# Moving the query and key squares of the attention head groups from VectorE to ScalarE, with their own semaphore and a separate key-square buffer

A Trainium2 kernel in raw Bass, reviewed for correctness before it was run.

## The reference

~~~python
import math
import jax, jax.numpy as jnp
from jax import lax
import numpy as np
D_MODEL = 2048
BATCH = 1
SEQ = 256
DEPTH = 2
CHUNK = 64
N_A = max(1, DEPTH // 2)
N_B = DEPTH - N_A
EPS = 1e-6
PLE_DIM = 256
D_FF = 4 * D_MODEL
SSM_EXPAND = 2
D_INNER = SSM_EXPAND * D_MODEL
SSM_HEADDIM = 64
SSM_HEADS = D_INNER // SSM_HEADDIM
SSM_GROUPS = 8
SSM_STATE = 128
CONV_W = 4
GN = SSM_GROUPS * SSM_STATE
CONV_DIM = D_INNER + 2 * GN
IN_PROJ_DIM = D_INNER + CONV_DIM + SSM_HEADS
MLA_HEADS = 16
QK_NOPE = 128
QK_ROPE = 64
QK_HEAD = QK_NOPE + QK_ROPE
V_HEAD = 128
Q_LORA = 512
KV_LORA = 512
ROPE_THETA = 10000.0
Q_BLOCK = 128
kernel_name = 'yoco_mamba2_mla_hybrid'
def rmsnorm(x, g):
    xf = x.astype(jnp.float32)
    y = xf * lax.rsqrt(jnp.mean(xf * xf, axis=-1, keepdims=True) + EPS)
    return (y * g.astype(jnp.float32)).astype(x.dtype)
def rope(x, positions):
    half = x.shape[-1] // 2
    freqs = ROPE_THETA ** (-jnp.arange(half, dtype=jnp.float32) / half)
    ang = positions.astype(jnp.float32)[..., None] * freqs
    ang = ang.reshape(ang.shape[:2] + (1,) * (x.ndim - 3) + (half,))
    cos, sin = jnp.cos(ang), jnp.sin(ang)
    xf = x.astype(jnp.float32)
    x1, x2 = xf[..., :half], xf[..., half:]
    return jnp.concatenate([x1 * cos - x2 * sin, x2 * cos + x1 * sin], axis=-1).astype(x.dtype)
def causal_depthwise_conv(u, w, b):
    out = lax.conv_general_dilated(
        u, w[:, None, :].astype(u.dtype), window_strides=(1,), padding=[(CONV_W - 1, 0)],
        dimension_numbers=('NWC', 'WIO', 'NWC'), feature_group_count=u.shape[-1])
    return out + b.astype(u.dtype)
def ssd_chunked_scan(x, a, bm, cm):
    bsz, s, h, p = x.shape
    g, n = bm.shape[-2:]
    hg = h // g
    nc = s // CHUNK
    x = x.reshape(bsz, nc, CHUNK, g, hg, p)
    a = a.reshape(bsz, nc, CHUNK, g, hg).transpose(0, 1, 3, 4, 2)
    bm = bm.reshape(bsz, nc, CHUNK, g, n)
    cm = cm.reshape(bsz, nc, CHUNK, g, n)
    a_cs = jnp.cumsum(a, axis=-1)
    causal = jnp.tril(jnp.ones((CHUNK, CHUNK), dtype=bool))
    seg = a_cs[..., :, None] - a_cs[..., None, :]
    decay = jnp.exp(jnp.where(causal, seg, -jnp.inf))
    cb = jnp.einsum('bclgn,bcsgn->bcgls', cm, bm)
    y_diag = jnp.einsum('bcgls,bcghls,bcsghp->bclghp', cb, decay, x)
    decay_states = jnp.exp(a_cs[..., -1:] - a_cs)
    states = jnp.einsum('bclgn,bcghl,bclghp->bcghpn', bm, decay_states, x)
    chunk_decay = jnp.exp(a_cs[..., -1])
    def step(carry, inp):
        st, dec = inp
        return carry * dec[..., None, None] + st, carry
    init = jnp.zeros((bsz, g, hg, p, n), dtype=x.dtype)
    _, prev_states = lax.scan(step, init, (jnp.moveaxis(states, 1, 0), jnp.moveaxis(chunk_decay, 1, 0)))
    prev_states = jnp.moveaxis(prev_states, 0, 1)
    y_off = jnp.einsum('bclgn,bcghpn,bcghl->bclghp', cm, prev_states, jnp.exp(a_cs))
    return (y_diag + y_off).reshape(bsz, s, h, p)
def mamba2_mixer(hn, w_in, conv_w, conv_b, dt_bias, a_log, d_skip, norm_g, w_out):
    bsz, s, _ = hn.shape
    zxbcdt = hn @ w_in
    z = zxbcdt[..., :D_INNER]
    xbc = zxbcdt[..., D_INNER:D_INNER + CONV_DIM]
    dt = zxbcdt[..., D_INNER + CONV_DIM:]
    xbc = jax.nn.silu(causal_depthwise_conv(xbc, conv_w, conv_b))
    xs = xbc[..., :D_INNER].reshape(bsz, s, SSM_HEADS, SSM_HEADDIM).astype(jnp.float32)
    bm = xbc[..., D_INNER:D_INNER + GN].reshape(bsz, s, SSM_GROUPS, SSM_STATE).astype(jnp.float32)
    cm = xbc[..., D_INNER + GN:].reshape(bsz, s, SSM_GROUPS, SSM_STATE).astype(jnp.float32)
    dt = jax.nn.softplus(dt.astype(jnp.float32) + dt_bias.astype(jnp.float32))
    a = -jnp.exp(a_log.astype(jnp.float32))
    y = ssd_chunked_scan(xs * dt[..., None], dt * a, bm, cm)
    y = y + d_skip.astype(jnp.float32)[:, None] * xs
    y = y.reshape(bsz, s, D_INNER) * jax.nn.silu(z.astype(jnp.float32))
    y = rmsnorm(y.reshape(bsz, s, SSM_GROUPS, D_INNER // SSM_GROUPS),
                norm_g.reshape(SSM_GROUPS, D_INNER // SSM_GROUPS)).reshape(bsz, s, D_INNER)
    return y.astype(hn.dtype) @ w_out
def mla_shared_kv(h, kv_in_norm, w_dkv, ckv_norm, w_kr, w_uk, w_uv, k_nope_norm, k_rope_norm, positions):
    bsz, s, _ = h.shape
    hn = rmsnorm(h, kv_in_norm)
    c_kv = rmsnorm(hn @ w_dkv, ckv_norm)
    k_rope = rope(rmsnorm(hn @ w_kr, k_rope_norm), positions)
    k_nope = rmsnorm((c_kv @ w_uk).reshape(bsz, s, MLA_HEADS, QK_NOPE), k_nope_norm)
    v = (c_kv @ w_uv).reshape(bsz, s, MLA_HEADS, V_HEAD)
    return k_nope, k_rope, v
def chunk_causal_attention(q_nope, q_rope, k_nope, k_rope, v):
    bsz, s, h, _ = q_nope.shape
    nb = s // Q_BLOCK
    scale = QK_HEAD ** -0.5
    qn = jnp.moveaxis(q_nope.reshape(bsz, nb, Q_BLOCK, h, QK_NOPE), 1, 0)
    qr = jnp.moveaxis(q_rope.reshape(bsz, nb, Q_BLOCK, h, QK_ROPE), 1, 0)
    key_chunk = jnp.arange(s) // CHUNK
    def one_block(args):
        i, qn_b, qr_b = args
        sc = (jnp.einsum('bqhd,bkhd->bhqk', qn_b, k_nope)
              + jnp.einsum('bqhr,bkr->bhqk', qr_b, k_rope)).astype(jnp.float32) * scale
        q_chunk = (i * Q_BLOCK + jnp.arange(Q_BLOCK)) // CHUNK
        mask = key_chunk[None, :] <= q_chunk[:, None]
        probs = jax.nn.softmax(jnp.where(mask, sc, -jnp.inf), axis=-1)
        return jnp.einsum('bhqk,bkhd->bqhd', probs.astype(v.dtype), v)
    out = lax.map(one_block, (jnp.arange(nb), qn, qr))
    return jnp.moveaxis(out, 0, 1).reshape(bsz, s, h * V_HEAD)
def mla_mixer(hn, w_dq, cq_norm, w_uq, q_nope_norm, q_rope_norm, w_o, k_nope, k_rope, v, positions):
    bsz, s, _ = hn.shape
    c_q = rmsnorm(hn @ w_dq, cq_norm)
    q = (c_q @ w_uq).reshape(bsz, s, MLA_HEADS, QK_HEAD)
    q_nope = rmsnorm(q[..., :QK_NOPE], q_nope_norm)
    q_rope = rope(rmsnorm(q[..., QK_NOPE:], q_rope_norm), positions)
    return chunk_causal_attention(q_nope, q_rope, k_nope, k_rope, v) @ w_o
def sq_relu_mlp(hn, w1, w2):
    return jnp.square(jax.nn.relu(hn @ w1)) @ w2
def per_layer_input(h, p_i, g, w_gate, w_proj):
    gate = jax.nn.sigmoid(rmsnorm(h, g) @ w_gate)
    return h + gate * (p_i @ w_proj)
def setup_inputs(seed: int = 0) -> dict:
    key = jax.random.key(seed)
    keys = list(jax.random.split(key, 48))
    f32 = jnp.float32
    def nk():
        return keys.pop()
    def nrm(shape, fan_in, scale=1.0):
        return jax.random.normal(nk(), shape, f32) * (scale * fan_in ** -0.5)
    def gain(shape):
        return 1.0 + 0.05 * jax.random.normal(nk(), shape, f32)
    out_s = (2.0 * DEPTH) ** -0.5
    x = jax.random.normal(nk(), (BATCH, SEQ, D_MODEL), f32)
    p = jax.random.normal(nk(), (DEPTH, BATCH, SEQ, PLE_DIM), f32)
    positions = jnp.tile(jnp.arange(SEQ, dtype=jnp.int32)[None, :], (BATCH, 1))
    dt = jnp.exp(jax.random.uniform(nk(), (N_A, SSM_HEADS), f32, math.log(1e-3), math.log(1e-1)))
    return {
        'x': x,
        'p': p,
        'positions': positions,
        'ln_mix': gain((DEPTH, D_MODEL)),
        'ln_mlp': gain((DEPTH, D_MODEL)),
        'mlp_w1': nrm((DEPTH, D_MODEL, D_FF), D_MODEL),
        'mlp_w2': nrm((DEPTH, D_FF, D_MODEL), D_FF, out_s),
        'ple_norm': gain((DEPTH, D_MODEL)),
        'ple_gate_w': nrm((DEPTH, D_MODEL, D_MODEL), D_MODEL),
        'ple_proj_w': nrm((DEPTH, PLE_DIM, D_MODEL), PLE_DIM, out_s),
        'ssm_in_w': nrm((N_A, D_MODEL, IN_PROJ_DIM), D_MODEL),
        'ssm_conv_w': nrm((N_A, CONV_W, CONV_DIM), CONV_W),
        'ssm_conv_b': 0.02 * jax.random.normal(nk(), (N_A, CONV_DIM), f32),
        'ssm_dt_bias': dt + jnp.log(-jnp.expm1(-dt)),
        'ssm_a_log': jnp.log(jax.random.uniform(nk(), (N_A, SSM_HEADS), f32, 1.0, 16.0)),
        'ssm_d': gain((N_A, SSM_HEADS)),
        'ssm_norm': gain((N_A, D_INNER)),
        'ssm_out_w': nrm((N_A, D_INNER, D_MODEL), D_INNER, out_s),
        'kv_in_norm': gain((D_MODEL,)),
        'w_dkv': nrm((D_MODEL, KV_LORA), D_MODEL),
        'ckv_norm': gain((KV_LORA,)),
        'w_kr': nrm((D_MODEL, QK_ROPE), D_MODEL),
        'w_uk': nrm((KV_LORA, MLA_HEADS * QK_NOPE), KV_LORA),
        'w_uv': nrm((KV_LORA, MLA_HEADS * V_HEAD), KV_LORA),
        'k_nope_norm': gain((QK_NOPE,)),
        'k_rope_norm': gain((QK_ROPE,)),
        'w_dq': nrm((N_B, D_MODEL, Q_LORA), D_MODEL),
        'cq_norm': gain((N_B, Q_LORA)),
        'w_uq': nrm((N_B, Q_LORA, MLA_HEADS * QK_HEAD), Q_LORA),
        'q_nope_norm': gain((N_B, QK_NOPE)),
        'q_rope_norm': gain((N_B, QK_ROPE)),
        'mla_out_w': nrm((N_B, MLA_HEADS * V_HEAD, D_MODEL), MLA_HEADS * V_HEAD, out_s),
    }
def reference(x, p, positions, ln_mix, ln_mlp, mlp_w1, mlp_w2, ple_norm, ple_gate_w, ple_proj_w,
              ssm_in_w, ssm_conv_w, ssm_conv_b, ssm_dt_bias, ssm_a_log, ssm_d, ssm_norm, ssm_out_w,
              kv_in_norm, w_dkv, ckv_norm, w_kr, w_uk, w_uv, k_nope_norm, k_rope_norm,
              w_dq, cq_norm, w_uq, q_nope_norm, q_rope_norm, mla_out_w):
    h = x
    shared = None
    for i in range(DEPTH):
        hn = rmsnorm(h, ln_mix[i])
        if i < N_A:
            j = i
            h = h + mamba2_mixer(hn, ssm_in_w[j], ssm_conv_w[j], ssm_conv_b[j], ssm_dt_bias[j],
                                 ssm_a_log[j], ssm_d[j], ssm_norm[j], ssm_out_w[j])
        else:
            j = i - N_A
            if shared is None:
                shared = mla_shared_kv(h, kv_in_norm, w_dkv, ckv_norm, w_kr, w_uk, w_uv,
                                       k_nope_norm, k_rope_norm, positions)
            k_nope, k_rope, v = shared
            h = h + mla_mixer(hn, w_dq[j], cq_norm[j], w_uq[j], q_nope_norm[j], q_rope_norm[j],
                              mla_out_w[j], k_nope, k_rope, v, positions)
        h = h + sq_relu_mlp(rmsnorm(h, ln_mlp[i]), mlp_w1[i], mlp_w2[i])
        h = per_layer_input(h, p[i], ple_norm[i], ple_gate_w[i], ple_proj_w[i])
    return h
_drawn_inputs = setup_inputs
def setup_inputs(seed=0):
    import zlib
    import numpy as np
    out = dict(_drawn_inputs(seed))
    spreads = {}
    factors = {'ple_norm': 8.0,
     'ssm_conv_b': 4.566,
     'ssm_d': 3.398,
     'kv_in_norm': 8.0,
     'ckv_norm': 8.0,
     'k_nope_norm': 8.0,
     'k_rope_norm': 8.0,
     'cq_norm': 8.0,
     'q_nope_norm': 8.0,
     'q_rope_norm': 8.0}
    for name, (base, spread) in spreads.items():
        noise = np.random.default_rng([zlib.crc32(name.encode()), seed]).standard_normal(out[name].shape)
        drawn = base * np.exp(spread * noise) if base else spread * noise
        out[name] = __import__('jax').numpy.asarray(drawn.astype(out[name].dtype))
    for name, factor in factors.items():
        out[name] = (out[name] * factor).astype(out[name].dtype)
    return out
~~~

## The kernel before

This version passed the check below.

Parts that the change does not touch are left out, as marked.

~~~python
import math
from contextlib import ExitStack, contextmanager
import numpy as np
import concourse.bass as bass
from concourse import mybir
F32, F32R, BF16, I32 = mybir.dt.float32, mybir.dt.float32r, mybir.dt.bfloat16, mybir.dt.int32
ALU, ACT, AX = mybir.AluOpType, mybir.ActivationFunctionType, mybir.AxisListType
P = 128
TOK, NT = 256, 2
D = 2048
KT = D // P
D_FF = 4 * D
PLE = 256
EPS = 1e-6
D_INNER, HEADS, HDIM, GROUPS, STATE, CONV_W = 2 * D, 64, 64, 8, 128, 4
GW = D_INNER // GROUPS
GH = HEADS // GROUPS
GN = GROUPS * STATE
CONV_TILES = (D_INNER + 2 * GN) // P
COL_Z, COL_X, COL_B = 0, D_INNER, 2 * D_INNER
COL_DT = 2 * D_INNER + 2 * GN
MH, NOPE, ROPE, VH, LORA = 16, 128, 64, 128, 512
QH = NOPE + ROPE
HALF = ROPE // 2
QUADS, QUAD = 4, 4
THETA = 10000.0
SCALE = float(QH) ** -0.5
NB = D // 512
RAW, SPL = 8, 4
MASKED = -1e30
TINY = 1e-30
CHUNK = 64
SCRATCH = 8960
Q2 = QUAD * QH - 512
STAT = 80
PI_IN = 3.1415925
HADDS = 2 * (4 * NB + NB) + (GROUPS + 1) * NB
V_MIX, V_MLP, V_PLE, V_KVIN, V_CKV, V_CQ, V_KN, V_QN = 0, 32, 64, 96, 112, 116, 120, 121
V_CONV = 128
V_SSM = 384
DT, DA, NCS, WGT, SKIP = 0, 2, 4, 6, 8
class Walk:
# ... lines 43 to 48 left out
    def tick(self, name):
        k = self.k.get(name, 0)
        self.k[name] = k + 1
        return k
    def now(self, name, less=0):
        return self.at(name, self.k.get(name, 0) - less)
    def skip(self, name, n=1):
        self.k[name] = self.k.get(name, 0) + n
    @contextmanager
    def rounds(self, count, per):
        start, held = dict(self.k), dict(self.busy)
        with self.eng.Fori(0, count) as i:
            self.i, self.per = i, per
            yield i
        for name in set(per) | set(self.k):
            met, one = self.k.get(name, 0) - start.get(name, 0), per.get(name.rstrip("'"), 0)
            assert met in (0, one), (name, met, one)
            self.k[name] = start.get(name, 0) + count * one
        for banks, (name, k) in self.busy.items():
            if held.get(banks) == (name, k):
                continue
            assert (name, k) == (held[banks][0], held[banks][1] + per[name]), (banks, name, k, held[banks])
            self.busy[banks] = name, k + (count - 1) * per[name]
        self.i, self.per = None, {}
MLP_ROUND = {"G": 64, "act": 4, "ahi": 4, "Tu": 4, "r": 4, "sq": 4, "hadd": 4, "dv": 0, "ac": 0}
SSD_ROUND = {"G": 24, "hadd": 4, "act": 1, "ahi": 1, "gp": 1, "gc": 1, "Tb": 1, "xd": 1, "seg": 2, "ex": 2,
             "Tcb": 1, "off": 1, "mm": 1, "Ty": 1, "yg": 1, "ys": 1, "yr": 1, "yn": 1, "Tyt": 1, "tm": 1,
             "xr": 1, "sz": 1, "Tc": 1, "c0": 1, "cv": 1, "si": 1, "dv": 5, "ac": 0}
QUAD_ROUND = {"G": 8, "ev": 4, "st": 2, "qrs": 2, "qn": 1, "kn": 1, "qrot": 1, "Tq": 3, "qt": 3, "sc": 4, "mx": 4, "pe": 4,
              "pn": 4, "Tpt": 4, "ptc": 4, "To": 4, "ahi": 4, "act": 4, "dv": 10, "ac": 0}
def trunk_kernel(nc, x, p, positions, ln_mix, ln_mlp, mlp_w1, mlp_w2, ple_norm, ple_gate_w, ple_proj_w,
                 ssm_in_w, ssm_conv_w, ssm_conv_b, ssm_dt_bias, ssm_a_log, ssm_d, ssm_norm, ssm_out_w,
                 kv_in_norm, w_dkv, ckv_norm, w_kr, w_uk, w_uv, k_nope_norm, k_rope_norm,
                 w_dq, cq_norm, w_uq, q_nope_norm, q_rope_norm, mla_out_w, out):
    ctx = ExitStack()
    with ctx:
        def sb(name, shape, dt=F32):
            return ctx.enter_context(nc.sbuf_tensor(name, shape, dt))
        def sem(name):
            return ctx.enter_context(nc.semaphore(name))
        NH = NT * QUAD
        h = sb("h", [P, NT, D])
        xa = sb("xa_hi", [P, KT, TOK], F32R), sb("xa_lo", [P, KT, TOK], F32R)
        ya = sb("ya_hi", [P, KT, TOK], F32R), sb("ya_lo", [P, KT, TOK], F32R)
        raw = sb("raw", [P, RAW, 2, 512])
        w_hi, w_lo = sb("w_hi", [P, SPL, 2, 512], F32R), sb("w_lo", [P, SPL, 2, 512], F32R)
        pt = sb("pt_hi", [P, 2, TOK], F32R), sb("pt_lo", [P, 2, TOK], F32R)
        ident, upper = sb("ident", [P, P]), sb("upper", [P, P])
        identb, maskb = sb("identb", [P, P], BF16), sb("maskb", [P, P], BF16)
        amask = sb("amask", [P, 3 * P], BF16)
        vt = sb("vt", [P, 4 * P])
        bc = sb("bc", [P, 5, 64])
        hq = sb("hq", [P, 10, HEADS])
        cos, sin = sb("cos", [P, NT, HALF]), sb("sin", [P, NT, HALF])
        ssq, rstd = sb("ssq", [P, 6, NT, NB]), sb("rstd", [P, 6, NT])
        power = sb("power", [P, 6, 16])
        r_sb, sq_sb, tmp = sb("r_sb", [P, NT, 512]), sb("sq_sb", [P, NT, 512]), sb("tmp", [P, 4, TOK])
# ... lines 106 to 109 left out
        at = [0]
        def part(*shape):
            n, a = math.prod(shape), at[0]
            at[0] += n
# ... lines 114 to 119 left out
            return v
        bct = part(2, GROUPS, TOK)
        late = at[0]
        dec = [part(GH, P), part(GH, P)]
        xdt = part(NT, GH, HDIM)
        sz = part(NT, 512)
        bg, cbo = part(2, TOK), part(P)
        hqg, gng, gcv, ysum, yroot = part(10, GH), part(4), part(5, 4), part(NT), part(NT)
        xs_t = r_sb[:, :, :].rearrange("p t n -> p (t n)").rearrange("p (a b) -> p a b", a=4)
        y4 = sq_sb[:, :, :].rearrange("p t (h d) -> p t h d", h=GH)
        xw = tmp[:, 0:2, :].rearrange("p a b -> p (a b)").rearrange("p (a b) -> p a b", a=GH)
        carried = tmp[:, 2:4, :].rearrange("p a b -> p (a b)").rearrange("p (a b) -> p a b", a=GH)
        at[0] = 0
        vrows, pos_f, freq = part(4, P), part(NT), part(HALF)
        ang, turns = part(NT, HALF), part(NT, HALF)
        at[0] = late
        pad = [part(NT, HEADS) for _ in range(4)]
        at[0] = 0
        prj, p_sb = part(NT, D), part(NT, PLE)
        at[0] = 0
        qf, sqf = part(NT, QUAD * QH), part(NT, QUAD * QH)
        q8, sq8 = (v.rearrange("p t n -> p (t n)").rearrange("p (n d) -> p n d", d=QH) for v in (qf, sqf))
        ktm, vtm = part(NT, 512), part(NT, 512)
        k_t, q_t = (v[:, :, :].rearrange("p t n -> p (t n)").rearrange("p (a b) -> p a b", a=QUAD)
                    for v in (r_sb, sq_sb))
        qr_t = tmp[:, :, :]
        qrp, kr_t = part(NT * QUAD, P), part(TOK)
        prob = [part(3 * P), part(3 * P)]
        prob_t = part(3 * P)
        kr_tm, krp = part(NT, ROPE), part(NT, P)
        bank = [ctx.enter_context(nc.psum_tensor(f"acc{n}", [P, 512], F32)) for n in range(4)]
        acc = {"A": bank[0:2], "B": bank[2:4]}
        tp = ctx.enter_context(nc.psum_tensor("tp", [P, 4, TOK], F32))
        mid = [ctx.enter_context(nc.psum_tensor(f"mid{n}", [P, 512], F32)) for n in range(2)]
        tflat = tp[:, :, :].rearrange("p a b -> p (a b)")
        ttok = tflat.rearrange("p (t n) -> p t n", t=NT)
        tbank = tflat[:, 0:512]
        s_raw = [sem(f"loaded{n}") for n in range(RAW)]
        S = {n: sem(n) for n in (
            "hi",
            "lo",
            "used",
            "ahi",
            "act",
            "tm",
            "Th",
            "Tu",
            "Tp",
            "r",
            "sq",
            "hadd",
            "sums",
            "rs",
            "dv", "ac", "po",
            "setup", "vec", "loads", "xin", "pin", "Tv", "vt", "rope_arg", "rope",
            "dt_x", "dt_e", "dt_u", "dt_ln", "dt_a", "Tcs", "dt_w", "dt_exp",
            "xr",
            "Tc",
            "gc",
            "c0",
            "cv",
            "si",
            "gp",
            "Tb",
            "xd",
            "seg",
            "ex",
            "Tcb",
            "off",
            "mm",
            "Ty",
            "sz",
            "yg",
            "ys",
            "yr",
            "yn",
            "Tyt",
            "pj",
            "gs",
            "outd",
            "ev",
            "csq",
            "crs",
            "cn",
            "Tkr",
            "krt",
            "st", "qrs",
            "qn", "kn",
            "qrot",
            "Tq", "qt",
            "sc",
            "mx",
            "pe",
            "pn",
            "Tpt", "ptc",
            "To")}
        block = ctx.enter_context(nc.Block())
        taps_t = vt[:, V_CONV:V_CONV + 5 * CONV_TILES].rearrange("p (k c) -> p k c", k=CONV_W + 1)
        in_w, out_w = ssm_in_w[0], ssm_out_w[0]
        def c512(start):
            return slice(start, start + 512)
        def row_tiles(weight):
            return weight.rearrange("(r p) n -> p r n", p=P)
        def narrow(v):
            return v.rearrange("p k n -> p (k n)").rearrange("p (k n) -> p k n", n=64)
        @block.sync
        def _(sp):
            w = Walk(sp)
            def load(view, dst=lambda v: v):
                g = w.tick("G")
                if g >= RAW:
                    sp.wait_ge(S["lo"], w.at("G", g - RAW + 1))
                sp.dma_start(dst(raw[:, g % RAW]), view).then_inc(s_raw[g % RAW], 16)
            def unit(weight, cols, r0=0):
# ... lines 234 to 286 left out
            heads(0)
            with w.rounds(QUADS - 1, QUAD_ROUND) as i:
                heads(i + 1)
            v = row_tiles(mla_out_w[0])
# ... lines 291 to 299 left out
        def _(pool):
            w = Walk(pool)
            def own(ins):
                ins.then_inc(S["po"], 1)
                w.tick("po")
                pool.wait_ge(S["po"], w.now("po"))
            values = (-0.5, EPS, 1.0 / D, 1.0 / LORA, 1.0 / NOPE, 1.0 / ROPE)
            for n, v in enumerate(values):
                pool.memset(power[:, n], v)
            pool.memset(upper[:, :], 1.0)
# ... lines 310 to 312 left out
            pool.memset(amask[:, :], 0.0)
            for n in range(HALF):
                pool.memset(freq[:, n:n + 1], float(np.float32(THETA) ** np.float32(-n / HALF)))
            own(pool.memset(vrows, 0.0))
            pool.affine_select(out=ident[:, :], in_=ident[:, :], compare_op=ALU.not_equal, fill=1.0,
# ... lines 318 to 343 left out
            rows(V_SSM, row128(ssm_norm[0]))
            def root(src, n, dst):
                m = dst.shape[1]
                own(pool.tensor_tensor(dst, src, power[:, values.index(1.0 / n), 0:m], ALU.mult))
                own(pool.tensor_tensor(dst, dst, power[:, 1, 0:m], ALU.add))
                return pool.tensor_tensor(dst, dst, power[:, 0, 0:m], ALU.pow)
# ... lines 350 to 375 left out
            root(small[:, 4:6], ROPE, small[:, 10:12]).then_inc(S["crs"], 1)
            q4 = qf.rearrange("p t (n d) -> p t n d", d=QH)
            qrp4 = qrp.rearrange("p (t n) d -> p t n d", t=NT)
            spread = lambda v: v[:, :, :].unsqueeze(2).to_broadcast([P, NT, QUAD, HALF])
            with w.rounds(QUADS, {"po": 10}) as i:
                pool.wait_ge(S["st"], 2 * i + 1)
                root(small[:, 16:24], NOPE, small[:, 48:56]).then_inc(S["qrs"], 1)
                own(root(small[:, 32:40], ROPE, small[:, 64:72]))
                pool.wait_ge(S["st"], 2 * i + 2)
                root(small[:, 24:32], NOPE, small[:, 56:64]).then_inc(S["qrs"], 1)
                qr = q8[:, :, NOPE:QH]
                own(pool.tensor_tensor(qr, qr, small[:, 64:72].unsqueeze(2).to_broadcast([P, NH, ROPE]), ALU.mult))
                own(pool.tensor_tensor(qr, qr, bc[:, 3].unsqueeze(1).to_broadcast([P, NH, ROPE]), ALU.mult))
                a, b = q4[:, :, :, NOPE:NOPE + HALF], q4[:, :, :, NOPE + HALF:QH]
                pool.tensor_tensor(qrp4[:, :, :, 0:HALF], a, spread(cos), ALU.mult)
                pool.tensor_tensor(qrp4[:, :, :, HALF:ROPE], b, spread(cos), ALU.mult)
                pool.tensor_tensor(b, b, spread(sin), ALU.mult)
                own(pool.tensor_tensor(a, a, spread(sin), ALU.mult))
                pool.tensor_tensor(qrp4[:, :, :, 0:HALF], qrp4[:, :, :, 0:HALF], b, ALU.subtract)
                pool.tensor_tensor(qrp4[:, :, :, HALF:ROPE], qrp4[:, :, :, HALF:ROPE], a, ALU.add)\
                    .then_inc(S["qrot"], 1)
            for n in (4, 5):
                stream_root(n)
# ... lines 399 to 404 left out
        def _(act):
            w = Walk(act)
            def own(ins):
                ins.then_inc(S["ac"], 1)
                w.tick("ac")
                act.wait_ge(S["ac"], w.now("ac"))
            def split(cols=512):
                g = w.tick("G")
# ... lines 413 to 423 left out
            def take(dst, pair, signal, func=ACT.Copy, n=None, late=0, root=None):
# ... lines 425 to 431 left out
                return job
            def act_hi(dst, src=None, event=None):
                def job(before=None):
                    name = event or "tm"
                    act.wait_ge(S[name], w.at(name, w.tick(name) + 1))
                    w.tick("ahi")
                    act.activation(dst, tmp[:, :, :] if src is None else src, ACT.Copy)\
                        .then_inc(S["ahi"], 1)
                return job
            def squares(src, dst, signal):
                if "junk" in w.busy:
                    name, k = w.busy["junk"]
# ... lines 444 to 541 left out
            unit({3: [gate_z], 6: [decays(0)]})
            w.skip("hadd", 4)
            unit({0: [cb_between], 1: [decays(1)], 3: [y_sums, act_hi(tiles(ya, 0))],
                  7: [sums(1, 0), act_hi(tiles(xa, 0))]})
            def mlp(layer, pp, first):
                n = 1 + 3 * layer
                src = tp[:, :, :]
                def middle(pair, j):
                    return {3: [take(lambda t: r_sb[:, t], pair, "r", ACT.Relu, n)],
                            5: [act_hi(tiles(ya, j), src, "Tu")]}
                unit(first)
                act.wait_ge(S["rs"], n + 1)
# ... lines 554 to 596 left out
            def take_c(dst, pair, col, late=0):
                def job(before):
                    act.wait_ge(S["rs"], 4)
                    take(dst, pair, "ev", n=3, late=late)(before)
                    act.wait_ge(S["ev"], w.now("ev"))
                    squares(dst, lambda t: small[:, col + t:col + t + 1], "csq")
                return job
# ... lines 604 to 610 left out
            take_c(lambda t: sq_sb[:, t], "A", 2)(start)
            split()
            split(Q2)
            take_c(lambda t: kr_tm[:, t], "B", 4, late=1)(start)
            split(Q2)
            act_hi(tiles(xa, 1))()
            def copied(dst, gain):
                act.wait_ge(S["Tq"], w.at("Tq", w.tick("Tq") + 1))
                w.tick("qt")
                act.activation(dst, tp[:, :, :], ACT.Copy, scale=gain).then_inc(S["qt"], 1)
            def exps(j):
                act.wait_ge(S["mx"], w.at("mx", w.tick("mx") + 1))
                b = STAT + 8 * (j % 2)
                act.activation(prob[j % 2][:, 0:P], mid[j % 2][:, 0:P], ACT.Exp, scale=SCALE,
                               bias=small[:, b + 2:b + 3], accum_out=small[:, b + 4:b + 5])
                w.tick("pe")
                act.activation(prob[j % 2][:, P:3 * P], mid[j % 2][:, P:3 * P], ACT.Exp, scale=SCALE,
                               bias=small[:, b + 3:b + 4], accum_out=small[:, b + 5:b + 6])\
                    .then_inc(S["pe"], 1)
            def prob_copy():
                act.wait_ge(S["Tpt"], w.at("Tpt", w.tick("Tpt") + 1))
                w.tick("ptc")
                act.activation(prob_t, tflat[:, 0:3 * P], ACT.Copy).then_inc(S["ptc"], 1)
            def take_heads(start):
                jobs = (take(lambda t: qf[:, t, 0:512], "A", "ev", late=2),
                        take(lambda t: qf[:, t, 512:512 + Q2], "B", "ev", late=4),
                        take(lambda t: ktm[:, t], "A", "ev", late=6), take(lambda t: vtm[:, t], "B", "ev", late=8))
                return [lambda job=job: job(start) for job in jobs]
            def attend(i, beside):
                def out_hi(j):
                    head = slice(i * QUAD + j, i * QUAD + j + 1) if isinstance(i, int) else \
                        bass.ds(i * QUAD + j, 1)
                    act_hi(ya[0][:, head], tflat[:, 512:512 + TOK], "To")()
                steps = (lambda: copied(q_t, vt[:, V_QN:V_QN + 1]), lambda: copied(qr_t, 1.0),
                         lambda: copied(k_t, vt[:, V_KN:V_KN + 1]),
                         lambda: exps(0), lambda: exps(1), prob_copy, lambda: out_hi(0),
                         prob_copy, lambda: exps(2), lambda: out_hi(1),
                         prob_copy, lambda: exps(3), lambda: out_hi(2), prob_copy, lambda: out_hi(3))
                for n, step in enumerate(steps):
                    for job in beside.get(n, ()):
                        job()
                    step()
            qa, qb, keys, values = take_heads(start + 1)
            qa()
            split()
            split()
            qb()
            act.wait_ge(S["Tkr"], 1)
            act.activation(kr_t, tflat[:, 0:TOK], ACT.Copy).then_inc(S["krt"], 1)
            split()
            split()
            keys()
            values()
            split()
            split()
            short_split = lambda: split(Q2)
            with w.rounds(QUADS - 1, QUAD_ROUND) as i:
                qa, qb, keys, values = take_heads(w.k["G"] - 2)
                attend(i, {2: [short_split], 3: [short_split, split, qa], 4: [split], 5: [qb, split],
                           6: [keys], 9: [split], 12: [split], 14: [split]})
                values()
            attend(QUADS - 1, {1: [split], 2: [split], 3: [split], 4: [split], 5: [split],
                               7: [split], 8: [split], 10: [split], 11: [split], 13: [split]})
# ... lines 674 to 679 left out
        def _(dve):
            w = Walk(dve)
            def own(ins):
                ins.then_inc(S["dv"], 1)
                w.tick("dv")
                dve.wait_ge(S["dv"], w.now("dv"))
            def on(event, n=None):
                dve.wait_ge(S[event], w.at(event, w.tick(event) + 1))
            def signal(ins, event):
# ... lines 689 to 701 left out
            def tiles(dst, blk):
                return dst[0][:, 4 * blk:4 * blk + 4], dst[1][:, 4 * blk:4 * blk + 4]
            def lo(dst, src=None):
                def job(before=None):
                    on("ahi")
                    signal(dve.tensor_tensor(dst[1], tmp[:, :, :] if src is None else src,
                                             dst[0].bitcast(F32), ALU.subtract), "act")
                return job
            def gain(col, event="Th"):
                def job(before=None):
                    on(event)
                    g = gng if col is None else vt[:, col:col + 4]
                    signal(dve.tensor_tensor(tmp[:, :, :], tp[:, :, :],
                                             g.unsqueeze(2).to_broadcast([P, 4, TOK]), ALU.mult), "tm")
                return job
            def add(pair, blk, late=0):
# ... lines 718 to 723 left out
                return job
            on("Tv")
            dve.tensor_copy(vt[:, :], tbank).then_inc(S["vt"], 1)
            for blk in range(NB):
# ... lines 728 to 774 left out
            def conv_taps(taps, lags):
                def job(before=None):
                    if lags[0] == 1:
                        on("c0")
                    for d in lags:
                        for j in range(4):
# ... lines 781 to 793 left out
            def x_dt(before=None):
                on("gp")
                on("Tb")
                for t in range(NT):
                    v = ttok[:, t].rearrange("p (h d) -> p h d", h=GH)
# ... lines 799 to 802 left out
            def decay_cb(b):
                def job(before=None):
                    on("ex")
                    if b == 0:
                        on("off")
                    v = tflat[:, 2 * P * b:2 * P * b + P].unsqueeze(1).to_broadcast([P, GH, P])
                    last = dve.tensor_tensor(dec[b], v, dec[b], ALU.mult)
# ... lines 810 to 812 left out
            def y_gate(before=None):
                on("Ty")
                dve.tensor_tensor(carried, tbank.rearrange("p (h d) -> p h d", h=GH),
                                  heads(carried, WGT + 1), ALU.mult)
# ... lines 817 to 819 left out
                own(dve.tensor_tensor(y4[:, 1], y4[:, 1], carried, ALU.add))
                on("sz")
                signal(dve.tensor_tensor(sq_sb[:, :, :], sq_sb[:, :, :], sz, ALU.mult), "yg")
            def y_norm(before=None):
                on("yr")
                for t in range(NT):
                    last = dve.tensor_scalar(sq_sb[:, t], sq_sb[:, t], yroot[:, t:t + 1], None, ALU.mult)
# ... lines 827 to 850 left out
            def mlp(layer, pp, first):
                def middle(pair, j):
                    def square(before):
                        on("r")
                        signal(dve.tensor_tensor(sq_sb[:, :, :], r_sb[:, :, :], r_sb[:, :, :], ALU.mult), "sq")
                    return {3: [square], 5: [lo(tiles(ya, j), tp[:, :, :])]}
# ... lines 857 to 869 left out
            def gates(layer, pp):
                def gated(j):
                    def job(before):
                        on("gs")
                        if j == 0:
                            dve.wait_ge(S["pj"], 4 * layer + 4)
# ... lines 876 to 902 left out
            def normal_cq(before):
                normalised(r_sb, 6, 1).then_inc(S["cn"], 1)
            jobs = {n: [kv(n // 2) if n % 2 == 0 else lo(tiles(xa, n // 2))] for n in range(8)}
            jobs[7].append(normal_cq)
            unit(jobs)
            dve.memset(krp, 0.0)
            own(dve.memset(qrp, 0.0))
            rest()
            gain(V_CQ)()
            lo(tiles(ya, 3))()
            rest()
            rest()
            rest(Q2)
            normalised(sq_sb, 8, 2).then_inc(S["cn"], 1)
            rest(Q2)
            gain(V_CKV)()
            lo(tiles(xa, 1))()
            dve.wait_ge(S["rope"], 1)
            def rotate(dst, v, cs, sn, a, b):
                dve.tensor_tensor(a, v[0], cs, ALU.mult)
                own(dve.tensor_tensor(b, v[1], sn, ALU.mult))
                own(dve.tensor_tensor(dst[0], a, b, ALU.subtract))
                dve.tensor_tensor(a, v[1], cs, ALU.mult)
                own(dve.tensor_tensor(b, v[0], sn, ALU.mult))
                return dve.tensor_tensor(dst[1], a, b, ALU.add)
            own(normalised(kr_tm, 10, 3))
            own(dve.tensor_tensor(kr_tm, kr_tm, bc[:, 4].unsqueeze(1).to_broadcast([P, NT, ROPE]), ALU.mult))
            two = lambda v: (v[:, :, 0:HALF], v[:, :, HALF:ROPE])
            pad_a, pad_b = sqf[:, 0, 0:NT * HALF], sqf[:, 1, 0:NT * HALF]
            pad_a, pad_b = (v.rearrange("p (a b) -> p a b", a=NT) for v in (pad_a, pad_b))
            rotate(two(krp), two(kr_tm), cos[:, :, :], sin[:, :, :], pad_a, pad_b).then_inc(S["cn"], 1)
            dve.wait_ge(S["cn"], 3)
            w.skip("ev", 3)
            qn = q8[:, :, 0:NOPE]
            k8 = ktm.rearrange("p t n -> p (t n)").rearrange("p (n d) -> p n d", d=NOPE)
            def q_sums():
                w.skip("ev")
                on("ev")
                own(dve.tensor_tensor(sqf, qf, qf, ALU.mult))
                dve.tensor_reduce(small[:, 32:40], sq8[:, :, NOPE:QH], AX.X, ALU.add)
                signal(dve.tensor_reduce(small[:, 16:24], sq8[:, :, 0:NOPE], AX.X, ALU.add), "st")
                dve.wait_ge(S["st"], w.now("st"))
            def q_scaled():
                on("qrs")
                signal(dve.tensor_tensor(qn, qn, small[:, 48:56].unsqueeze(2).to_broadcast([P, NH, NOPE]),
                                         ALU.mult), "qn")
            def k_sums():
                on("ev")
                w.skip("ev")
                sk = sqf[:, :, 0:512]
                own(dve.tensor_tensor(sk, ktm, ktm, ALU.mult))
                signal(dve.tensor_reduce(small[:, 24:32].rearrange("p (t n) -> p t n", t=NT),
                                         sk.rearrange("p t (n d) -> p t n d", d=NOPE), AX.X, ALU.add), "st")
            def k_scaled():
                on("qrs")
                signal(dve.tensor_tensor(k8, k8, small[:, 56:64].unsqueeze(2).to_broadcast([P, NH, NOPE]),
                                         ALU.mult), "kn")
            def attend(i, beside):
                def maxima(j):
                    on("sc")
                    b = STAT + 8 * (j % 2)
                    dve.tensor_reduce(small[:, b:b + 1], mid[j % 2][:, 0:P], AX.X, ALU.max)
                    own(dve.tensor_reduce(small[:, b + 1:b + 2], mid[j % 2][:, P:3 * P], AX.X, ALU.max))
                    signal(dve.tensor_scalar(small[:, b + 2:b + 4], small[:, b:b + 2], -SCALE, None, ALU.mult), "mx")
                def probabilities(j):
                    on("pe")
                    b = STAT + 8 * (j % 2)
                    own(dve.reciprocal(small[:, b + 6:b + 8], small[:, b + 4:b + 6]))
                    v = prob[j % 2]
                    dve.tensor_scalar(v[:, 0:P], v[:, 0:P], small[:, b + 6:b + 7], None, ALU.mult)
                    signal(dve.tensor_scalar(v[:, P:3 * P], v[:, P:3 * P], small[:, b + 7:b + 8], None, ALU.mult), "pn")
                def out_lo(j):
                    head = slice(i * QUAD + j, i * QUAD + j + 1) if isinstance(i, int) else \
                        bass.ds(i * QUAD + j, 1)
                    lo((ya[0][:, head], ya[1][:, head]), tflat[:, 512:512 + TOK].unsqueeze(1))()
                steps = ((maxima, 0), (maxima, 1), (probabilities, 0), (probabilities, 1), (out_lo, 0), (maxima, 2),
                         (probabilities, 2), (out_lo, 1), (maxima, 3), (out_lo, 2), (probabilities, 3), (out_lo, 3))
                for n, (step, j) in enumerate(steps):
                    for job in beside.get(n, ()):
                        job()
# ... lines 983 to 993 left out
            short_rest = lambda: rest(Q2)
            with w.rounds(QUADS - 1, QUAD_ROUND) as i:
                attend(i, {0: [short_rest, short_rest, rest], 1: [rest], 3: [rest], 6: [q_sums], 7: [k_sums, rest],
                           9: [q_scaled], 11: [k_scaled, rest]})
# ... lines 998 to 1007 left out
        def _(pe):
            w = Walk(pe)
            def hold(banks, event):
# ... lines 1011 to 1015 left out
                for b in banks:
                    w.busy[b] = event, k
            def on(event):
                pe.wait_ge(S[event], w.at(event + "'", w.tick(event + "'") + 1))
            def chunk(x, tile, pair, first, last, cols=512, view=None, k_n=2, signal=True):
# ... lines 1021 to 1035 left out
            def unit(x, pair, event, jobs=None, need=None):
                hold(pair, event)
                for n in range(8):
# ... lines 1039 to 1041 left out
                    for job in (jobs or {}).get(n, ()):
                        job()
            def flip(src, per, n, m):
                for j in range(n):
                    for t in range(m):
                        last = pe.transpose(per(j, t), src(j, t), ident[:, :])
                return last
            def feature(j, t):
# ... lines 1050 to 1077 left out
            def turn_rows():
                on("xr")
                hold("T", "cv")
                flip(lambda j, t: r_sb[:, t, P * j:P * j + P], feature, 4, NT).then_inc(S["Tc"], 1)
            def turn_back():
                on("si")
                hold("T", "xd")
                flip(lambda j, t: xs_t[:, j, t * P:t * P + P], lambda j, t: ttok[:, t, P * j:P * j + P], 4, NT)\
                    .then_inc(S["Tb"], 1)
            def exponents(b):
                def job():
                    if b == 0:
                        on("gp")
                    hold("M", "ex")
                    for m in range(2):
# ... lines 1093 to 1112 left out
            def turn_y():
                on("yn")
                hold("T", "act")
                flip(lambda j, t: sq_sb[:, t, P * j:P * j + P], feature, 4, NT).then_inc(S["Tyt"], 1)
            def out_piece(jobs, pairs):
                pe.wait_ge(S["act"], w.now("act"))
                for n in range(NB):
                    hold(pairs[n % 2], "hadd")
# ... lines 1121 to 1127 left out
            unit(xa, "B", "xr", {1: [turn_rows]})
            w.skip("si'", 4)
            unit(xa, "A", "sz", {1: [turn_rows]})
            unit(xa, "B", "xr", {0: [turn_back], 1: [exponents(0)], 3: [c_b], 4: [exponents(1)], 7: [y_products]})
# ... lines 1132 to 1141 left out
            def mlp(layer, pp, last_turn):
                def turn_middle():
                    on("sq")
                    hold("T", "act")
                    flip(lambda j, t: sq_sb[:, t, P * j:P * j + P], feature, 4, NT).then_inc(S["Tu"], 1)
# ... lines 1147 to 1180 left out
            def turn_c(n):
                def job():
                    src = (r_sb, sq_sb)[n]
                    pe.wait_ge(S["cn"], n + 1)
                    hold("T", "act")
                    flip(lambda j, t: src[:, t, P * j:P * j + P], feature, 4, NT).then_inc(S["Th"], 1)
                return job
            unit(xa, "A", "ev", {0: [turn_h(2, 0)], 2: [turn_h(3, 0)], 6: [turn_c(0)]}, needs(2))
# ... lines 1189 to 1208 left out
            fill(chunks)
            pe.wait_ge(S["cn"], 3)
            hold("T", "krt")
            flip(lambda j, t: krp[:, t], lambda j, t: tflat[:, t * P:t * P + P], 1, NT).then_inc(S["Tkr"], 1)
            fill(chunks, 3)
            pe.wait_ge(S["krt"], 1)
            def attend(chunks, plan):
# ... lines 1216 to 1221 left out
                for src, event in ((q4[:, :, :, 0:NOPE], "qn"), (r4, "qrot"), (k4, "kn")):
                    on(event)
                    hold("TU", "qt")
                    flip(lambda j, t: src[:, t, j], feature, QUAD, NT).then_inc(S["Tq"], 1)
                    beside()
                def scores(j):
                    if j >= 2:
                        pe.wait_ge(S["pe"], w.now("pe", 1 - j))
                    if j == 0:
                        pe.wait_ge(S["qt"], w.now("qt"))
                    m = mid[j % 2]
                    pe.matmul(m[:, 0:3 * P], identb[:, :], amask[:, :], start=True, stop=False)
                    for t, (a, b) in enumerate(((0, P), (P, 3 * P))):
                        rows = slice(t * P, t * P + P)
                        pe.matmul(m[:, a:b], q_t[:, j, rows], k_t[:, j, 0:b - a], start=False, stop=False)
                        last = pe.matmul(m[:, a:b], qr_t[:, j, rows], kr_t[:, 0:b - a], start=False, stop=t == 1)
                    last.then_inc(S["sc"], 1)
                def turn_probabilities(j):
                    on("pn")
                    hold("T", "ptc")
                    for n in range(3):
                        last = pe.transpose(tflat[:, n * P:n * P + P], prob[j % 2][:, n * P:n * P + P], ident[:, :])
                    last.then_inc(S["Tpt"], 1)
                def weigh(j):
                    if j == 0:
                        pe.wait_ge(S["ev"], w.at("ev", taken_out))
                    pe.wait_ge(S["ptc"], w.now("ptc"))
                    hold("U", "act")
                    v = [vtm[:, t, j * VH:(j + 1) * VH] for t in range(NT)]
                    o = tflat[:, 512:512 + TOK]
                    pe.matmul(o, v[0], prob_t[:, 0:TOK], start=True, stop=False)
                    pe.matmul(o[:, P:TOK], v[1], prob_t[:, TOK:3 * P], start=False, stop=True)\
                        .then_inc(S["To"], 1)
                scores(0)
                beside()
# ... lines 1257 to 1283 left out
_INS = ["x", "p", "positions", "ln_mix", "ln_mlp", "mlp_w1", "mlp_w2", "ple_norm", "ple_gate_w", "ple_proj_w",
# ... lines 1285 to 1287 left out
def kernel(**inputs):
# ... lines 1289 to 1292 left out
    for name in _INS:
        a = np.ascontiguousarray(inputs[name])
        arrays[f"in_{name}"] = a
        args.append(nc.dram_tensor(f"in_{name}", a.shape, mybir.dt.from_np(a.dtype), kind="ExternalInput").ap())
    out = nc.dram_tensor("out_0", (1, TOK, D), F32, kind="ExternalOutput").ap()
# ... lines 1298 to 1301 left out
~~~

## The change

The per-head RMS norms of q and k need the squares of `qf` and `ktm`, which VectorE computed just before its reductions. ScalarE now produces them with `ACT.Square` straight after it evacuates the projections. It announces each result on a new semaphore `hs`, so VectorE keeps only the reductions. The key squares get their own buffer `ksq`, which also takes over the rotary pads. That makes the self-waits on `st` and `cn` unnecessary, and the round counts are adjusted to match.

~~~diff
--- before.py
+++ after.py
@@ -73,10 +73,10 @@
 MLP_ROUND = {"G": 64, "act": 4, "ahi": 4, "Tu": 4, "r": 4, "sq": 4, "hadd": 4, "dv": 0, "ac": 0}
 SSD_ROUND = {"G": 24, "hadd": 4, "act": 1, "ahi": 1, "gp": 1, "gc": 1, "Tb": 1, "xd": 1, "seg": 2, "ex": 2,
              "Tcb": 1, "off": 1, "mm": 1, "Ty": 1, "yg": 1, "ys": 1, "yr": 1, "yn": 1, "Tyt": 1, "tm": 1,
              "xr": 1, "sz": 1, "Tc": 1, "c0": 1, "cv": 1, "si": 1, "dv": 5, "ac": 0}
-QUAD_ROUND = {"G": 8, "ev": 4, "st": 2, "qrs": 2, "qn": 1, "kn": 1, "qrot": 1, "Tq": 3, "qt": 3, "sc": 4, "mx": 4, "pe": 4,
-              "pn": 4, "Tpt": 4, "ptc": 4, "To": 4, "ahi": 4, "act": 4, "dv": 10, "ac": 0}
+QUAD_ROUND = {"G": 8, "ev": 4, "st": 2, "qrs": 2, "qn": 1, "kn": 1, "qrot": 1, "hs": 2, "Tq": 3, "qt": 3, "sc": 4, "mx": 4, "pe": 4,
+              "pn": 4, "Tpt": 4, "ptc": 4, "To": 4, "ahi": 4, "act": 4, "dv": 8, "ac": 0}
 def trunk_kernel(nc, x, p, positions, ln_mix, ln_mlp, mlp_w1, mlp_w2, ple_norm, ple_gate_w, ple_proj_w,
                  ssm_in_w, ssm_conv_w, ssm_conv_b, ssm_dt_bias, ssm_a_log, ssm_d, ssm_norm, ssm_out_w,
                  kv_in_norm, w_dkv, ckv_norm, w_kr, w_uk, w_uv, k_nope_norm, k_rope_norm,
                  w_dq, cq_norm, w_uq, q_nope_norm, q_rope_norm, mla_out_w, out):
@@ -146,8 +146,9 @@
         qrp, kr_t = part(NT * QUAD, P), part(TOK)
         prob = [part(3 * P), part(3 * P)]
         prob_t = part(3 * P)
         kr_tm, krp = part(NT, ROPE), part(NT, P)
+        ksq = part(NT, 512)
         bank = [ctx.enter_context(nc.psum_tensor(f"acc{n}", [P, 512], F32)) for n in range(4)]
         acc = {"A": bank[0:2], "B": bank[2:4]}
         tp = ctx.enter_context(nc.psum_tensor("tp", [P, 4, TOK], F32))
         mid = [ctx.enter_context(nc.psum_tensor(f"mid{n}", [P, 512], F32)) for n in range(2)]
@@ -202,8 +203,9 @@
             "crs",
             "cn",
             "Tkr",
             "krt",
+            "hs",
             "st", "qrs",
             "qn", "kn",
             "qrot",
             "Tq", "qt",
@@ -634,9 +636,17 @@
             def take_heads(start):
                 jobs = (take(lambda t: qf[:, t, 0:512], "A", "ev", late=2),
                         take(lambda t: qf[:, t, 512:512 + Q2], "B", "ev", late=4),
                         take(lambda t: ktm[:, t], "A", "ev", late=6), take(lambda t: vtm[:, t], "B", "ev", late=8))
-                return [lambda job=job: job(start) for job in jobs]
+                qa, qb, keys, values = [lambda job=job: job(start) for job in jobs]
+                def squared(job, dst, src):
+                    def both():
+                        job()
+                        act.wait_ge(S["ev"], w.now("ev"))
+                        w.tick("hs")
+                        act.activation(dst, src, ACT.Square).then_inc(S["hs"], 1)
+                    return both
+                return qa, squared(qb, sqf, qf), squared(keys, ksq, ktm), values
             def attend(i, beside):
                 def out_hi(j):
                     head = slice(i * QUAD + j, i * QUAD + j + 1) if isinstance(i, int) else \
                         bass.ds(i * QUAD + j, 1)
@@ -927,33 +937,25 @@
                 return dve.tensor_tensor(dst[1], a, b, ALU.add)
             own(normalised(kr_tm, 10, 3))
             own(dve.tensor_tensor(kr_tm, kr_tm, bc[:, 4].unsqueeze(1).to_broadcast([P, NT, ROPE]), ALU.mult))
             two = lambda v: (v[:, :, 0:HALF], v[:, :, HALF:ROPE])
-            pad_a, pad_b = sqf[:, 0, 0:NT * HALF], sqf[:, 1, 0:NT * HALF]
+            pad_a, pad_b = ksq[:, 0, 0:NT * HALF], ksq[:, 1, 0:NT * HALF]
             pad_a, pad_b = (v.rearrange("p (a b) -> p a b", a=NT) for v in (pad_a, pad_b))
             rotate(two(krp), two(kr_tm), cos[:, :, :], sin[:, :, :], pad_a, pad_b).then_inc(S["cn"], 1)
-            dve.wait_ge(S["cn"], 3)
-            w.skip("ev", 3)
             qn = q8[:, :, 0:NOPE]
             k8 = ktm.rearrange("p t n -> p (t n)").rearrange("p (n d) -> p n d", d=NOPE)
             def q_sums():
-                w.skip("ev")
-                on("ev")
-                own(dve.tensor_tensor(sqf, qf, qf, ALU.mult))
+                on("hs")
                 dve.tensor_reduce(small[:, 32:40], sq8[:, :, NOPE:QH], AX.X, ALU.add)
                 signal(dve.tensor_reduce(small[:, 16:24], sq8[:, :, 0:NOPE], AX.X, ALU.add), "st")
-                dve.wait_ge(S["st"], w.now("st"))
             def q_scaled():
                 on("qrs")
                 signal(dve.tensor_tensor(qn, qn, small[:, 48:56].unsqueeze(2).to_broadcast([P, NH, NOPE]),
                                          ALU.mult), "qn")
             def k_sums():
-                on("ev")
-                w.skip("ev")
-                sk = sqf[:, :, 0:512]
-                own(dve.tensor_tensor(sk, ktm, ktm, ALU.mult))
+                on("hs")
                 signal(dve.tensor_reduce(small[:, 24:32].rearrange("p (t n) -> p t n", t=NT),
-                                         sk.rearrange("p t (n d) -> p t n d", d=NOPE), AX.X, ALU.add), "st")
+                                         ksq.rearrange("p t (n d) -> p t n d", d=NOPE), AX.X, ALU.add), "st")
             def k_scaled():
                 on("qrs")
                 signal(dve.tensor_tensor(k8, k8, small[:, 56:64].unsqueeze(2).to_broadcast([P, NH, NOPE]),
                                          ALU.mult), "kn")
~~~

## The check

The check is the build for the chip, then a run in the instruction-level simulator with its race detector on. The run must end, and the outputs must be finite and agree with the reference within bounds. The ways it can end:

A. it passes
B. a data race: two accesses to the same memory (SBUF, PSUM or DRAM) that nothing orders, a PSUM bank conflict among them
C. a semaphore race: a wait that different increments can meet, or an increment or clear that is not ordered with a wait and can change what the wait sees
D. deadlock or hang: instructions wait on each other for ever, whether the build finds the cycle, the simulator stops, or the run times out
E. NaN or inf turns up in an output or on the way
F. wrong values: finite, but they differ from the reference by more than the check allows
G. a read of memory that was never written or still holds another tile's data, or an access out of bounds
H. the build refuses the kernel: no space, an operand or instruction that the hardware rules do not allow, or a check of the builder such as low-precision accumulation
I. the chip stops the program with an error

## The review, before the run

**`sqf` (ScalarE writes, VectorE reads).** This hand-off used to stay on one engine and now crosses two.
- RAW: the Square carries `.then_inc(S["hs"], 1)`, and `q_sums` begins with `on("hs")`.
- WAR into the next group: the second reduce of `q_sums` signals `st`. Pool waits `2 * i + 1` and increments `qrs`, `q_scaled` waits on that and signals `qn`, and PE turns q and signals `Tq`. ScalarE waits on `Tq` in `copied(q_t, ...)` at step 0. The next `qb` is at step 5, so the overwrite is ordered.
- The first reduce has no increment of its own, but it precedes the signalling one on the same engine, as before.

**`ksq`.** The chain is the same: `k_sums`, `st` 2i+2, `qrs`, `kn`, third `Tq`, then `copied(k_t, ...)` at step 2. `keys` is at step 6. Safe.

**Rotary pads.** The first `qb` now writes `sqf` before ScalarE waits for `Tkr`, while VectorE may still be in `rotate`. Pads left in `sqf` would race, but they moved to `ksq`. ScalarE's first write to `ksq` is in `keys()`, after `act.wait_ge(S["Tkr"], 1)`. PE gives `Tkr` only after `pe.wait_ge(S["cn"], 3)`, which is `rotate`'s last add. This closes the hazard, so the dropped `cn` self-wait protected nothing else: after `rotate` VectorE writes neither square buffer.

**Dropped `st` self-wait.** It kept `k_sums` from overwriting `sqf` under the q reductions. With `ksq` separate and no VectorE square, no such write remains.

**In-place scaling of `qf` and `ktm`.** ScalarE's Square reads them. VectorE scales them only after `qrs`, and Pool touches the rope columns only after `st` 2i+2. Both lie behind `hs`.

**ScalarE read after its own write.** `act.wait_ge(S["ev"], w.now("ev"))` follows `job()`, as `take_c` already does. For `qb` the wait also covers the earlier `qa`, so all 768 columns are written.

**Counts.**
- `hs`: ScalarE increments twice per group (`qb`, `keys`) and VectorE waits twice. The table says 2. With two from the pre-loop group, the waits in trip i are 3+2i and 4+2i.
- `dv`: four `maxima` and four `probabilities` each call `own` once, giving 8. The old 10 included the two removed squares.
- `ev`: VectorE now ticks it zero times per round, which `met in (0, one)` allows. Nothing shown on VectorE uses it afterwards.
- `st` stays at two per group, matching Pool's `2 * i + 1` and `2 * i + 2`.

**Deadlock.** Each `hs` wait stands where an `ev` wait stood. The Square needs only ScalarE's own earlier increment, so no new cycle appears. Before the loop, `rotate` does not depend on `hs`.

**Space.** Offsets are `qf` 0, `sqf` 1536, `ktm` 3072, `vtm` 4096, `qrp` 5120, `kr_t` 6144, `prob` 6400, `prob_t` 7168, `kr_tm` 7552, `krp` 7680 and `ksq` 7936 to 8960. `SCRATCH` is 8960, an exact fit. Old tenants there (`sz`, `bg`, `cbo`, `hqg` and the rest) belong to the state-space layer, finished long before through the residual and `rs` waits. `sqf` overlays `prj` of layer 0, whose reads precede `rs` 4.

**Operands and numerics.** Square runs SBUF to SBUF in fp32 with equal shapes and touches no PSUM bank. The Trainium skill's ScalarE page lists Square in the 1-ULP budget. The view `ksq.rearrange("p t (n d) -> p t n d", d=NOPE)` reduces to [P, 2, 4], matching the destination.

**Least trusted place.** The pads and the exact-fit `ksq` tail, because the unseen body of `part` holds any bounds check and unseen VectorE lines could still count `ev`. Nothing visible contradicts either.

Chances: A 88%, B 5%, C 1%, D 2%, E 0.5%, F 1%, G 1%, H 1.3%, I 0.2%.

Forecast: A.

## The result

The version passed the check.

## An earlier try

An earlier version of this change failed with a data race:

~~~text
RaceCondition: Single-core race (core 0)
WRITE(scratch) without proper synchronization with prior op READ(scratch) which is DVE instruction #1034, but this WRITE is only synchronized with DVE instructions through #1024.
Prior Instruction I-6333 : DVE TensorTensor wait:S[dv]>=75 out=[dt.float32@scratch_set+7712:[[8960, 128], [128, 2], [1, 32]]] in=[dt.float32@scratch_set+1536:[[8960, 128], [1, 64]], dt.float32@scratch_set+2304:[[8960, 128], [1, 64]]] op=AluOpType.add  update:S[cn]++1
Current Instruction I-3932 : ACT Activation wait:S[ev]>=5 out=[dt.float32@scratch_set+1536:[[8960, 128], [1, 1536]]] in=[dt.float32@scratch_set:[[8960, 128], [1, 1536]], 0, 1, 0] func=ActivationFunctionType.Square  update:S[hs]++1
~~~

From that version to this one:

~~~diff
--- before.py
+++ after.py
@@ -932,22 +932,21 @@
                 dve.tensor_tensor(a, v[0], cs, ALU.mult)
                 own(dve.tensor_tensor(b, v[1], sn, ALU.mult))
                 own(dve.tensor_tensor(dst[0], a, b, ALU.subtract))
                 dve.tensor_tensor(a, v[1], cs, ALU.mult)
                 own(dve.tensor_tensor(b, v[0], sn, ALU.mult))
                 return dve.tensor_tensor(dst[1], a, b, ALU.add)
             own(normalised(kr_tm, 10, 3))
             own(dve.tensor_tensor(kr_tm, kr_tm, bc[:, 4].unsqueeze(1).to_broadcast([P, NT, ROPE]), ALU.mult))
             two = lambda v: (v[:, :, 0:HALF], v[:, :, HALF:ROPE])
-            pad_a, pad_b = sqf[:, 0, 0:NT * HALF], sqf[:, 1, 0:NT * HALF]
+            pad_a, pad_b = ksq[:, 0, 0:NT * HALF], ksq[:, 1, 0:NT * HALF]
             pad_a, pad_b = (v.rearrange("p (a b) -> p a b", a=NT) for v in (pad_a, pad_b))
             rotate(two(krp), two(kr_tm), cos[:, :, :], sin[:, :, :], pad_a, pad_b).then_inc(S["cn"], 1)
-            dve.wait_ge(S["cn"], 3)
             qn = q8[:, :, 0:NOPE]
             k8 = ktm.rearrange("p t n -> p (t n)").rearrange("p (n d) -> p n d", d=NOPE)
             def q_sums():
                 on("hs")
                 dve.tensor_reduce(small[:, 32:40], sq8[:, :, NOPE:QH], AX.X, ALU.add)
                 signal(dve.tensor_reduce(small[:, 16:24], sq8[:, :, 0:NOPE], AX.X, ALU.add), "st")
             def q_scaled():
                 on("qrs")
                 signal(dve.tensor_tensor(qn, qn, small[:, 48:56].unsqueeze(2).to_broadcast([P, NH, NOPE]),
~~~

## Which parts matter

Each of these was run through the same check:

- the change without its part at lines 638 to 638 (from `return [lambda job=job: job(start) for job in jobs]`) of the kernel before: deadlocked ("DeadlockException: Deadlock detected! / simulate(): machine quiescent with 52 timeline(s) still parked — deadlock: /   core 0 I-12099: parked on DeviceAcquire { device: Engine { engine: PE, component: WAIT_STAGE }, role: OTHER, parts: DeviceParts { mask: 65535, mode: 0 } }")
- the change without its part at lines 931 to 935 (from `pad_a, pad_b = sqf[:, 0, 0:NT * HALF], sqf[:, 1, 0:NT * HALF]`) of the kernel before: failed with a data race ("RaceCondition: Single-core race (core 0) / WRITE(scratch) without proper synchronization with prior op READ(scratch) which is DVE instruction #1034, but this WRITE is only synchronized with DVE instructions through #1024. / Prior Instruction I-6333 : DVE TensorTensor wait:S[dv]>=75 out=[dt.float32@scratch_set+7712:[[8960, 128], [128, 2], [1, 32]]] in=[dt.float32@scratch_set+1536:[[8960, 128], [1, 64]], dt.float32@scratch_set+2304:[[8960, 128], [1, 64]]] op=AluOpType.add  update:S[cn]++1")
- the change without its part at lines 939 to 955 (from `w.skip("ev")`) of the kernel before: was refused by the build ("AssertionError: ('dv', 10, 8) /   line 1306, in kernel: trunk_kernel(nc, *args, out) /   line 689, in trunk_kernel: @block.vector")

## Why

The change adds one producer of squares, ScalarE, and one consumer, VectorE, with the semaphore `hs` between them. It passes because every buffer that ScalarE now writes has a chain behind it that ends at VectorE's last use.

**The rotary pads.** This place decided between passing and failing.
- ScalarE's order before the loop is `qa()`, two splits, `qb()`, then `act.wait_ge(S["Tkr"], 1)`, and later `keys()`. So the first Square into `sqf` comes before ScalarE has waited for anything that follows `rotate`.
- The earlier try kept the pads in `sqf` and raced. The prior op reads +1536 and +2304, which are `sqf[:, 0]` and `sqf[:, 1]` (1536 + 768). It writes +7712, the second rotary half in `krp` (7680 + 32, 32 columns per token tile), so it is `rotate`'s last add.
- The write is a Square over +1536 that waits for `ev` at 5. Three `take_c` results make 3, `qa` makes 4 and `qb` makes 5, so it is the Square of the `qb` before the loop.
- With `pad_a, pad_b = ksq[:, 0, 0:NT * HALF], ksq[:, 1, 0:NT * HALF]` the pads lie in a buffer that ScalarE first writes in `keys()`. By then ScalarE has waited for `Tkr`, PE gives `Tkr` only after `pe.wait_ge(S["cn"], 3)`, and the third `cn` is that same add.
- The run without the part at lines 931 to 935 keeps VectorE's `dve.wait_ge(S["cn"], 3)` and shows the same race. That wait holds VectorE and does not order ScalarE's first Square; after `rotate` VectorE writes neither square buffer, and the final version passes without the wait.

**The increments of `hs`.** `squared` ticks and increments `hs` once for `qb` and once for `keys`, and `q_sums` and `k_sums` each wait once. Without the part at line 638, ScalarE has no line that raises `hs`, while VectorE still runs `on("hs")`. That run deadlocked for want of an increment. The build did not stop it, since `assert met in (0, one)` accepts an engine that never ticks a name.

**The `dv` count.** Four `maxima` and four `probabilities` call `own` once each, so 8. With the old sums kept, two more `own` calls make 10, and the build refused with `('dv', 10, 8)`.

**`sqf` and `ksq` between groups.** VectorE's reductions signal `st`, Pool answers with `qrs`, and VectorE then signals `qn` or `kn`. PE turns the heads and signals `Tq`, and ScalarE's `copied` waits for it at steps 0 and 2. The next Squares are at steps 5 and 6. The old self-wait on `st` kept VectorE's key squares off `sqf` while the q sums read it. A separate `ksq` removes that need. Had the key squares stayed in `sqf`, ScalarE would write them with no wait on `st` in between; not run.

**ScalarE reading its own output.** `act.wait_ge(S["ev"], w.now("ev"))` stands between the evacuation and the Square. Leaving it out is not run.

**Space.** `krp` ends at 7936 and `ksq` at 8960, which equals `SCRATCH`. The race report confirms the row length of 8960 and the start of `krp`.

**What the evidence does not settle.** No passing run drops only one of the two waits on `st` and `cn`. The VectorE calls for the group before the loop are in lines left out, so their `hs` count is inferred from the pass. The deadlock message shown names a parked PE instruction, not the `hs` wait.

## On a chip

A simulator pass leaves open how the new Squares sit beside `Exp` in ScalarE's activation tables: the Trainium skill's ScalarE page (Activation LUTs) says that a function missing from the active set gives a wrong result without a fault, and that the compiler back end normally places a load of about 2.7 µs at each change of set. Whether `Square` shares the set used for `Exp` here, and so whether the move saves time, rests on nothing shown.

## The review in hindsight

The review was right, and the step that decided it was the paragraph on the rotary pads. It saw that the first `qb` writes `sqf` "before ScalarE waits for `Tkr`, while VectorE may still be in `rotate`", and said that pads left in `sqf` would race. The earlier try and the run without lines 931 to 935 both failed exactly there.

It closed the suspicion by a chain of lines and did not lean on the look of the edit: `keys()` after the wait for `Tkr`, `Tkr` after `cn` 3, `cn` 3 from `rotate`'s last add. Its offsets also hold, since +7712 in the race report is its `krp` start of 7680 plus 32. Its count of 8 for `dv` agrees with the build's refusal at 10.

It could have said that the round table does not catch an engine that never ticks `hs`. It quoted `met in (0, one)` only to clear `ev`. The run without line 638 shows the other side of that rule: the build let it through, and it deadlocked in the simulator.

## What to carry to other kernels

When work moves from one engine to another, list every other use of the buffer it writes, scratch pads included: uses that program order and self-waits on one engine kept apart now need a cross-engine chain. A wait on the old engine does not by itself hold the new one. Among the new writer's own waits before its first write, look for one that can be met only after the old engine's last use of the buffer has completed. A count check that accepts zero will not find a missing producer, so match increments to waits by hand.
